# Moving the second expert matrix's loads from the sync queue to the scalar engine's queue in the expert loop

A Trainium2 kernel in raw Bass, reviewed for correctness before it was run.

## The reference

~~~python
import jax, jax.numpy as jnp
from jax import lax
import numpy as np
D_MODEL = 1024
BATCH = 1
SEQ = 256
DEPTH = 1
DEC_BATCH = 8
DEC_SEQ = 4
PAST_LEN = 2048
PAGE_SIZE = 128
D_MIX = D_MODEL
W_RWKV = D_MIX // 2
N_R = 64
H_R = W_RWKV // N_R
LORA_W = D_MODEL // 16
LORA_A = D_MODEL // 16
LORA_G = D_MODEL // 8
R_PROJ = 3 * W_RWKV + LORA_W + LORA_A + LORA_G
GN_EPS = 64e-5
W_GDN = D_MIX - W_RWKV
D_G = 128
H_G = W_GDN // D_G
GDN_CONV_DIM = 3 * W_GDN
CONV_W = 4
G_PROJ = GDN_CONV_DIM + W_GDN + 2 * H_G
P_TOT = R_PROJ + G_PROJ
GDN_CHUNK = 64
N_MEM = 256
H_X = 4
D_X = D_MODEL // H_X
N_EXPERTS = 32
TOP_K = 4
D_FF = D_MODEL
SWIGLU_LIMIT = 7.0
SWIGLU_ALPHA = 1.702
MOE_BLOCK = 128
RMS_EPS = 1e-6
kernel_name = 'hymba_rwkv7_gdn_memx_moe_step'
F32 = jnp.float32
def rmsnorm(x, g, eps=RMS_EPS):
    xf = x.astype(F32)
    y = xf * lax.rsqrt(jnp.mean(xf * xf, axis=-1, keepdims=True) + eps)
    return (y * g.astype(F32)).astype(x.dtype)
def l2norm(x, eps=1e-6):
    xf = x.astype(F32)
    return xf * lax.rsqrt(jnp.sum(xf * xf, axis=-1, keepdims=True) + eps)
def rwkv7_recurrence(r, wl, k, v, kk, a, s0):
    def step(s, inp):
        r_t, wl_t, k_t, v_t, kk_t, a_t = inp
        sa = jnp.einsum('bhvk,bhk->bhv', s, -kk_t)
        s = (s * jnp.exp(wl_t)[:, :, None, :]
             + sa[..., None] * (kk_t * a_t)[:, :, None, :]
             + v_t[..., None] * k_t[:, :, None, :])
        return s, jnp.einsum('bhvk,bhk->bhv', s, r_t)
    xs = tuple(jnp.moveaxis(t, 1, 0) for t in (r, wl, k, v, kk, a))
    s, ys = lax.scan(step, s0, xs)
    return jnp.moveaxis(ys, 0, 1), s
def gated_delta_chunked(q, k, v, g, beta, s0, chunk):
    b, t, h, _ = q.shape
    dv = v.shape[-1]
    pad = (-t) % chunk
    n = (t + pad) // chunk
    def blocks(x):
        x = jnp.pad(x, [(0, 0), (0, pad)] + [(0, 0)] * (x.ndim - 2))
        x = x.reshape((b, n, chunk) + x.shape[2:])
        return jnp.moveaxis(x, 3, 1)
    q, k, v, g, beta = (blocks(x) for x in (q, k, v, g, beta))
    gc = jnp.cumsum(g, axis=-1)
    tril = jnp.tril(jnp.ones((chunk, chunk), bool))
    strict = jnp.tril(jnp.ones((chunk, chunk), bool), -1)
    diff = gc[..., :, None] - gc[..., None, :]
    decay = jnp.where(tril, jnp.exp(jnp.where(tril, diff, 0.0)), 0.0)
    k_beta = k * beta[..., None]
    lmat = jnp.where(strict, jnp.einsum('bhnik,bhnjk->bhnij', k_beta, k) * decay, 0.0)
    eye = jnp.eye(chunk, dtype=q.dtype)
    tmat = lax.linalg.triangular_solve(eye + lmat, jnp.broadcast_to(eye, lmat.shape),
                                       left_side=True, lower=True, unit_diagonal=True)
    u = jnp.einsum('bhnij,bhnjv->bhniv', tmat, v * beta[..., None])
    w = jnp.einsum('bhnij,bhnjk->bhnik', tmat, k_beta * jnp.exp(gc)[..., None])
    attn = jnp.where(tril, jnp.einsum('bhnik,bhnjk->bhnij', q, k) * decay, 0.0)
    g_last = gc[..., -1]
    k_tail = k * jnp.exp(g_last[..., None] - gc)[..., None]
    q_dec = q * jnp.exp(gc)[..., None]
    def step(s, inp):
        u_i, w_i, qd_i, a_i, kt_i, gl_i = inp
        v_new = u_i - jnp.einsum('bhck,bhkv->bhcv', w_i, s)
        o = jnp.einsum('bhck,bhkv->bhcv', qd_i, s) + jnp.einsum('bhcd,bhdv->bhcv', a_i, v_new)
        s = s * jnp.exp(gl_i)[..., None, None] + jnp.einsum('bhck,bhcv->bhkv', kt_i, v_new)
        return s, o
    xs = tuple(jnp.moveaxis(x, 2, 0) for x in (u, w, q_dec, attn, k_tail, g_last))
    s, o = lax.scan(step, s0, xs)
    o = jnp.transpose(o, (1, 0, 3, 2, 4)).reshape(b, n * chunk, h, dv)[:, :t]
    return o, s
def rwkv7_group(pr, shift_prev, s0, lp):
    b, t, _ = pr.shape
    prev = jnp.concatenate([shift_prev[:, None, :].astype(pr.dtype), pr[:, :-1]], axis=1)
    xm = (pr + (prev - pr) * lp['mu_shift']).astype(F32)
    r = xm[..., :W_RWKV]
    k = xm[..., W_RWKV:2 * W_RWKV]
    v = xm[..., 2 * W_RWKV:3 * W_RWKV]
    o = 3 * W_RWKV
    w_lo = xm[..., o:o + LORA_W]
    a_lo = xm[..., o + LORA_W:o + LORA_W + LORA_A]
    g_lo = xm[..., o + LORA_W + LORA_A:]
    logw = -jax.nn.softplus(-(lp['w0'] + jnp.tanh(w_lo) @ lp['w2_decay'])) - 0.5
    wl = -jnp.exp(logw)
    a = jax.nn.sigmoid(lp['a0'] + a_lo @ lp['a2_iclr'])
    g = jax.nn.sigmoid(g_lo) @ lp['g2_gate']
    hs = lambda z: z.reshape(b, t, H_R, N_R)
    kk = l2norm(hs(k * lp['k_k']))
    k = k * (1.0 + (a - 1.0) * lp['k_a'])
    r_h, k_h, v_h = hs(r), hs(k), hs(v)
    y, s = rwkv7_recurrence(r_h, hs(wl), k_h, v_h, kk, hs(a), s0.astype(F32))
    mean = jnp.mean(y, axis=-1, keepdims=True)
    var = jnp.mean(jnp.square(y - mean), axis=-1, keepdims=True)
    yn = ((y - mean) * lax.rsqrt(var + GN_EPS)).reshape(b, t, W_RWKV) * lp['lnx_w'] + lp['lnx_b']
    bonus = jnp.sum(r_h * k_h * lp['r_k'], axis=-1, keepdims=True) * v_h
    out = (yn + bonus.reshape(b, t, W_RWKV)) * g
    return out.astype(pr.dtype), pr[:, -1], s
def gdn_group(pg, conv_buf, s0, lp):
    b, t, _ = pg.shape
    raw = pg[..., :GDN_CONV_DIM]
    z = pg[..., GDN_CONV_DIM:GDN_CONV_DIM + W_GDN].astype(F32)
    bb = pg[..., GDN_CONV_DIM + W_GDN:GDN_CONV_DIM + W_GDN + H_G].astype(F32)
    aa = pg[..., GDN_CONV_DIM + W_GDN + H_G:].astype(F32)
    xp = jnp.concatenate([conv_buf.astype(raw.dtype), raw], axis=1)
    cw = lp['conv_w']
    conv = xp[:, 0:t] * cw[0]
    for j in range(1, CONV_W):
        conv = conv + xp[:, j:j + t] * cw[j]
    qkv = jax.nn.silu(conv.astype(F32))
    hs = lambda zz: zz.reshape(b, t, H_G, D_G)
    q = l2norm(hs(qkv[..., :W_GDN])) * (D_G ** -0.5)
    k = l2norm(hs(qkv[..., W_GDN:2 * W_GDN]))
    v = hs(qkv[..., 2 * W_GDN:])
    beta = jax.nn.sigmoid(bb)
    g = -jnp.exp(lp['a_log'].astype(F32)) * jax.nn.softplus(aa + lp['dt_bias'])
    o, s = gated_delta_chunked(q, k, v, g, beta, s0.astype(F32), min(GDN_CHUNK, t))
    o = o * lax.rsqrt(jnp.mean(o * o, axis=-1, keepdims=True) + RMS_EPS) * lp['gdn_norm_w']
    o = o * jax.nn.silu(hs(z))
    return o.reshape(b, t, W_GDN).astype(pg.dtype), xp[:, -(CONV_W - 1):], s
def parallel_mixer(h, shift_prev, s_r, conv_buf, s_g, lp):
    proj = h @ lp['w_in']
    y_r, shift_new, s_r_new = rwkv7_group(proj[..., :R_PROJ], shift_prev, s_r, lp)
    y_g, conv_new, s_g_new = gdn_group(proj[..., R_PROJ:], conv_buf, s_g, lp)
    y = jnp.concatenate([y_r, y_g], axis=-1) @ lp['w_out']
    return y, shift_new, s_r_new, conv_new, s_g_new
def memory_kv(mem, g, wk, wv):
    b, m, _ = mem.shape
    hm = rmsnorm(mem, g)
    return (hm @ wk).reshape(b, m, H_X, D_X), (hm @ wv).reshape(b, m, H_X, D_X)
def memory_cross_attention(h, mk, mv, wq, wo):
    b, t, _ = h.shape
    q = (h @ wq).reshape(b, t, H_X, D_X)
    s = jnp.einsum('bthd,bmhd->bhtm', q, mk.astype(q.dtype)).astype(F32) * (D_X ** -0.5)
    p = jax.nn.softmax(s, axis=-1).astype(h.dtype)
    o = jnp.einsum('bhtm,bmhd->bthd', p, mv.astype(h.dtype)).reshape(b, t, H_X * D_X)
    return o @ wo
def routed_ffn(h, lp):
    n_tok, d = h.shape
    logits = h.astype(F32) @ lp['router_w'].astype(F32) + lp['router_b'].astype(F32)
    top_v, top_i = lax.top_k(logits, TOP_K)
    gates = jax.nn.softmax(top_v, axis=-1)
    n_assign = n_tok * TOP_K
    flat_e = top_i.reshape(n_assign)
    flat_tok = jnp.arange(n_assign, dtype=jnp.int32) // TOP_K
    order = jnp.argsort(flat_e)
    sorted_e = flat_e[order]
    counts = jnp.bincount(flat_e, length=N_EXPERTS)
    padded = (counts + MOE_BLOCK - 1) // MOE_BLOCK * MOE_BLOCK
    starts = jnp.cumsum(counts) - counts
    pends = jnp.cumsum(padded)
    pstarts = pends - padded
    dest = pstarts[sorted_e] + jnp.arange(n_assign, dtype=jnp.int32) - starts[sorted_e]
    n_blocks = -(-(n_assign + N_EXPERTS * (MOE_BLOCK - 1)) // MOE_BLOCK)
    m_rows = n_blocks * MOE_BLOCK
    tok_sorted = flat_tok[order]
    row_tok = jnp.full((m_rows,), n_tok, jnp.int32).at[dest].set(tok_sorted)
    block_e = jnp.clip(jnp.searchsorted(pends, jnp.arange(n_blocks, dtype=jnp.int32) * MOE_BLOCK,
                                        side='right'), 0, N_EXPERTS - 1)
    h_pad = jnp.concatenate([h, jnp.zeros((1, d), h.dtype)], axis=0)
    xb = h_pad[row_tok].reshape(n_blocks, MOE_BLOCK, d)
    w1, b1, w2, b2 = lp['w1_e'], lp['b1_e'], lp['w2_e'], lp['b2_e']
    def expert_block(args):
        xe, e = args
        hc = xe @ w1[e] + b1[e]
        hg = jnp.minimum(hc[:, :D_FF], SWIGLU_LIMIT)
        hl = jnp.clip(hc[:, D_FF:], -SWIGLU_LIMIT, SWIGLU_LIMIT)
        act = hg * jax.nn.sigmoid(SWIGLU_ALPHA * hg) * (hl + 1.0)
        return act @ w2[e] + b2[e]
    yb = lax.map(expert_block, (xb, block_e)).reshape(m_rows, d)
    contrib = yb[dest] * gates.reshape(n_assign)[order][:, None].astype(yb.dtype)
    return jax.ops.segment_sum(contrib, tok_sorted, num_segments=n_tok).astype(h.dtype)
def decoder_layer(x, mk, mv, shift_prev, s_r, conv_buf, s_g, lp):
    y, shift_new, s_r_new, conv_new, s_g_new = parallel_mixer(
        rmsnorm(x, lp['norm_mix']), shift_prev, s_r, conv_buf, s_g, lp)
    x = x + y
    x = x + memory_cross_attention(rmsnorm(x, lp['norm_cross']), mk, mv, lp['wq_x'], lp['wo_x'])
    b, t, d = x.shape
    x = x + routed_ffn(rmsnorm(x, lp['norm_ffn']).reshape(b * t, d), lp).reshape(b, t, d)
    return x, shift_new, s_r_new, conv_new, s_g_new
def setup_inputs(seed: int = 0) -> dict:
    key = jax.random.key(seed)
    ks = iter(jax.random.split(key, 64))
    nrm = lambda shape, scale: scale * jax.random.normal(next(ks), shape, F32)
    uni = lambda shape, lo, hi: jax.random.uniform(next(ks), shape, F32, lo, hi)
    L = DEPTH
    dt = jnp.exp(uni((L, H_G), float(np.log(1e-3)), float(np.log(1e-1))))
    return {
        'x_prompt': nrm((BATCH, SEQ, D_MODEL), 1.0),
        'x_sample': nrm((DEC_BATCH, DEC_SEQ, D_MODEL), 1.0),
        'mem_prompt': nrm((BATCH, N_MEM, D_MODEL), 1.0),
        'state_rwkv': nrm((L, DEC_BATCH, H_R, N_R, N_R), 0.5),
        'state_rwkv_shift': nrm((L, DEC_BATCH, R_PROJ), 1.0),
        'state_gdn': nrm((L, DEC_BATCH, H_G, D_G, D_G), 0.1),
        'state_gdn_conv': nrm((L, DEC_BATCH, CONV_W - 1, GDN_CONV_DIM), 1.0),
        'cache_mem_k': nrm((L, DEC_BATCH, N_MEM, H_X, D_X), 1.0),
        'cache_mem_v': nrm((L, DEC_BATCH, N_MEM, H_X, D_X), 1.0),
        'norm_mix': 1.0 + nrm((L, D_MODEL), 0.02),
        'w_in': nrm((L, D_MODEL, P_TOT), D_MODEL ** -0.5),
        'mu_shift': uni((L, R_PROJ), 0.0, 1.0),
        'w0': uni((L, W_RWKV), -6.0, -0.5),
        'w2_decay': nrm((L, LORA_W, W_RWKV), 0.1),
        'a0': nrm((L, W_RWKV), 0.5),
        'a2_iclr': nrm((L, LORA_A, W_RWKV), 0.1),
        'g2_gate': nrm((L, LORA_G, W_RWKV), LORA_G ** -0.5),
        'k_k': 0.85 + nrm((L, W_RWKV), 0.05),
        'k_a': 1.0 + nrm((L, W_RWKV), 0.05),
        'r_k': nrm((L, H_R, N_R), 0.1),
        'lnx_w': 1.0 + nrm((L, W_RWKV), 0.02),
        'lnx_b': nrm((L, W_RWKV), 0.02),
        'conv_w': nrm((L, CONV_W, GDN_CONV_DIM), CONV_W ** -0.5),
        'a_log': jnp.log(uni((L, H_G), 1.0, 16.0)),
        'dt_bias': dt + jnp.log(-jnp.expm1(-dt)),
        'gdn_norm_w': 1.0 + nrm((L, D_G), 0.02),
        'w_out': nrm((L, D_MIX, D_MODEL), D_MIX ** -0.5),
        'norm_cross': 1.0 + nrm((L, D_MODEL), 0.02),
        'norm_mem': 1.0 + nrm((L, D_MODEL), 0.02),
        'wq_x': nrm((L, D_MODEL, D_MODEL), D_MODEL ** -0.5),
        'wk_x': nrm((L, D_MODEL, D_MODEL), D_MODEL ** -0.5),
        'wv_x': nrm((L, D_MODEL, D_MODEL), D_MODEL ** -0.5),
        'wo_x': nrm((L, D_MODEL, D_MODEL), D_MODEL ** -0.5),
        'norm_ffn': 1.0 + nrm((L, D_MODEL), 0.02),
        'router_w': nrm((L, D_MODEL, N_EXPERTS), D_MODEL ** -0.5),
        'router_b': nrm((L, N_EXPERTS), 0.01),
        'w1_e': nrm((L, N_EXPERTS, D_MODEL, 2 * D_FF), D_MODEL ** -0.5),
        'b1_e': nrm((L, N_EXPERTS, 2 * D_FF), 0.01),
        'w2_e': nrm((L, N_EXPERTS, D_FF, D_MODEL), D_FF ** -0.5),
        'b2_e': nrm((L, N_EXPERTS, D_MODEL), 0.01),
        'final_norm': 1.0 + nrm((D_MODEL,), 0.02),
    }
def reference(x_prompt, x_sample, mem_prompt, state_rwkv, state_rwkv_shift, state_gdn, state_gdn_conv,
              cache_mem_k, cache_mem_v, norm_mix, w_in, mu_shift, w0, w2_decay, a0, a2_iclr, g2_gate,
              k_k, k_a, r_k, lnx_w, lnx_b, conv_w, a_log, dt_bias, gdn_norm_w, w_out,
              norm_cross, norm_mem, wq_x, wk_x, wv_x, wo_x,
              norm_ffn, router_w, router_b, w1_e, b1_e, w2_e, b2_e, final_norm):
    xp, xs = x_prompt, x_sample
    bp = x_prompt.shape[0]
    dt = x_prompt.dtype
    p_sr, p_sh, p_sg, p_cb, p_mk, p_mv = [], [], [], [], [], []
    s_sr, s_sh, s_sg, s_cb = [], [], [], []
    for l in range(DEPTH):
        lp = {
            'norm_mix': norm_mix[l], 'w_in': w_in[l], 'mu_shift': mu_shift[l], 'w0': w0[l],
            'w2_decay': w2_decay[l], 'a0': a0[l], 'a2_iclr': a2_iclr[l], 'g2_gate': g2_gate[l],
            'k_k': k_k[l], 'k_a': k_a[l], 'r_k': r_k[l], 'lnx_w': lnx_w[l], 'lnx_b': lnx_b[l],
            'conv_w': conv_w[l], 'a_log': a_log[l], 'dt_bias': dt_bias[l], 'gdn_norm_w': gdn_norm_w[l],
            'w_out': w_out[l], 'norm_cross': norm_cross[l], 'wq_x': wq_x[l], 'wo_x': wo_x[l],
            'norm_ffn': norm_ffn[l], 'router_w': router_w[l], 'router_b': router_b[l],
            'w1_e': w1_e[l], 'b1_e': b1_e[l], 'w2_e': w2_e[l], 'b2_e': b2_e[l],
        }
        mk, mv = memory_kv(mem_prompt, norm_mem[l], wk_x[l], wv_x[l])
        xp, sh, sr, cb, sg = decoder_layer(
            xp, mk, mv,
            jnp.zeros((bp, R_PROJ), dt), jnp.zeros((bp, H_R, N_R, N_R), F32),
            jnp.zeros((bp, CONV_W - 1, GDN_CONV_DIM), dt), jnp.zeros((bp, H_G, D_G, D_G), F32), lp)
        p_sr.append(sr.astype(dt)); p_sh.append(sh.astype(dt)); p_sg.append(sg.astype(dt))
        p_cb.append(cb.astype(dt)); p_mk.append(mk.astype(dt)); p_mv.append(mv.astype(dt))
        xs, sh, sr, cb, sg = decoder_layer(
            xs, cache_mem_k[l], cache_mem_v[l], state_rwkv_shift[l], state_rwkv[l],
            state_gdn_conv[l], state_gdn[l], lp)
        s_sr.append(sr.astype(dt)); s_sh.append(sh.astype(dt)); s_sg.append(sg.astype(dt))
        s_cb.append(cb.astype(dt))
    y_prompt = rmsnorm(xp, final_norm)
    y_sample = rmsnorm(xs, final_norm)
    return (y_prompt, y_sample,
            jnp.stack(p_sr), jnp.stack(p_sh), jnp.stack(p_sg), jnp.stack(p_cb), jnp.stack(p_mk), jnp.stack(p_mv),
            jnp.stack(s_sr), jnp.stack(s_sh), jnp.stack(s_sg), jnp.stack(s_cb))
_drawn_inputs = setup_inputs
def setup_inputs(seed=0):
    import zlib
    import numpy as np
    out = dict(_drawn_inputs(seed))
    spreads = {}
    factors = {'lnx_w': 2.687,
     'norm_cross': 3.996,
     'norm_mem': 2.737,
     'b1_e': 8.0,
     'b2_e': 8.0,
     'gdn_norm_w': 2.668,
     'lnx_b': 3.414,
     'router_b': 3.689}
    for name, (base, spread) in spreads.items():
        noise = np.random.default_rng([zlib.crc32(name.encode()), seed]).standard_normal(out[name].shape)
        drawn = base * np.exp(spread * noise) if base else spread * noise
        out[name] = __import__('jax').numpy.asarray(drawn.astype(out[name].dtype))
    for name, factor in factors.items():
        out[name] = (out[name] * factor).astype(out[name].dtype)
    return out
~~~

## The kernel before

This version passed the check below.

Parts that the change does not touch are left out, as marked.

~~~python
from contextlib import ExitStack
import concourse.bass as bass
from concourse import mybir
F32 = mybir.dt.float32
I32 = mybir.dt.int32
ALU = mybir.AluOpType
ACT = mybir.ActivationFunctionType
AXX = mybir.AxisListType.X
P = 128
D = 1024
KC = D // P
TP, NB, TS = 256, 8, 4
NS = NB * TS
T = TP + NS
TILES = [(0, P), (P, P), (TP, NS)]
HR, NR = 8, 64
HG, DG = 4, 128
PAIRS = HR * NR // P
R_PROJ = 3 * HR * NR + 256
R_TILES = R_PROJ // P
C_TILES = 3 * HG
CONV = 3 * HG * DG
CW = 4
Z0 = R_TILES + C_TILES
P_TOT = R_PROJ + CONV + HG * DG + 2 * HG
CR = 64
NCR = TP // CR
RW = 1 + TP + NB * (1 + TS)
GW = CW - 1 + TP + NB * (CW - 1 + TS)
NM = 256
HX, DX = 4, 256
NE, TOPK = 32, 4
RMS_EPS = 1e-6
GN_EPS = 64e-5
LIMIT, ALPHA = 7.0, 1.702
EXP_M05 = 0.6065306597126334
V_MU, V_A0, V_KK, V_KA, V_RK, V_LW, V_LB, V_CW, V_GN = 0, 14, 18, 22, 26, 30, 34, 38, 86
V_ROWS = 87
# ... lines 39 to 48 left out
DEAD = []
# ... lines 50 to 54 left out
def semaphores(nc, st, prefix):
    made = []
    def make(name):
        made.append(nc.alloc_semaphore(f"{prefix}_{name}"))
# ... lines 59 to 61 left out
def build(nc, a, out):
    DEAD.clear()
    outer = ExitStack()
    with outer:
        def sb(st, name, shape, dt=F32, side="left"):
            return st.enter_context(nc.sbuf_tensor(name, shape, dt, side=side))
        ps = outer.enter_context(nc.psum_tensor("ps", [P, 8, 512], F32))
# ... lines 69 to 147 left out
def mixer(nc, a, out, ahead, sb, ps, ident, ones, x, g8, stat, eps, norm_stage):
    st = ExitStack()
    with st:
# ... lines 151 to 171 left out
        with ld:
# ... lines 173 to 175 left out
            NG = 3
# ... lines 177 to 209 left out
            def make_masks(block):
                @block.gpsimd
                def _(pool):
# ... lines 213 to 234 left out
                    for lv in range(7):
                        B = 1 << lv
# ... lines 237 to 371 left out
S_BE, S_G, S_GC, S_NEG, S_EG, S_KT, S_GL, S_X, S_Y, S_U, S_DT, S_AL = range(12)
def rwkv_elementwise(nc, a, out, sb, ps, ident, eps, m):
    with ExitStack() as st:
# ... lines 375 to 539 left out
        NJ = CW - 1
# ... lines 541 to 638 left out
def gdn_elementwise(nc, a, sb, ps, ident, ones, eps, m):
    with ExitStack() as st:
# ... lines 641 to 656 left out
        NV = 10
# ... lines 658 to 805 left out
def over(ap, n, at=1):
    v = ap.unsqueeze(at)
    shape = list(v.shape)
    shape[at] = n
# ... lines 810 to 1138 left out
def prompt_chunks(nc, out, sb, ps, ident, ones, m):
    with ExitStack() as st:
        sem = semaphores(nc, st, "pc")
        NU, NG = NCR * PAIRS, 2 * HG
# ... lines 1143 to 1717 left out
class Cache:
    NK, NV = 2, 5
# ... lines 1720 to 1747 left out
        zeroed, q_ok, turned, kt_v, kt_a, s_done, mx_ok, e_ok, p_ok, pt_done, pm_ok, o_done, o_ok, ot_done = (
            sem(n) for n in ("zeroed", "q_ok", "turned", "kt_v", "kt_a", "s_done", "mx_ok", "e_ok", "p_ok", "pt_done",
                             "pm_ok", "o_done", "o_ok", "ot_done"))
        ch = Count(sem("chain"))
        with nc.Block() as block:
            @block.gpsimd
            def _(pool):
                nc.gpsimd.memset(qm[:, :, :, :], 0.0).then_inc(zeroed, 1)
                pool.wait_ge(zeroed, 1)
                nc.gpsimd.memset(pm[:, :, :, :], 0.0).then_inc(zeroed, 1)
            @block.sync
            def _(sp):
                for b in range(NK, NB):
                    sp.wait_ge(turned, 4 * (b - NK + 1))
                    cache.load_k(sp, b)
                for b in range(NV - NK, NV):
                    sp.wait_ge(turned, 4 * (NB - NV + b + 1))
                    cache.load_v(sp, b)
                for b in range(NV, NB):
                    sp.wait_ge(o_done, b - NV + 1)
                    cache.load_v(sp, b)
            @block.tensor
            def _(pe):
                def scores(b):
                    pe.wait_ge(kt_v, 2 * b + 2)
                    pe.wait_ge(kt_a, 2 * b + 2)
                    for dc in range(2):
                        for h in range(HX):
                            n, r = 2 * h + dc, slice(NS * h, NS * h + NS)
                            ins = nc.tensor.matmul(ps[r, 0, 0:NM], qm[:, n, b, :], kbT[:, b % 2, n, :],
                                                   start=(b == 0 and dc == 0), stop=(b == NB - 1 and dc == 1),
                                                   tile_position=(0, NS * h))
                    ins.then_inc(s_done, 1)
                for b in range(NB):
                    pe.wait_ge(k_in[b % NK], 16 * (b // NK + 1))
                    for q in range(4):
                        if b:
                            pe.wait_ge((kt_v, kt_a)[q % 2], 2 * (b - 1) + q // 2 + 1)
                        for j in range(2):
                            for i in range(2):
                                n = 2 * q + j
                                ins = nc.tensor.transpose(ps[:, 4 + q, NM * j + P * i:NM * j + P * i + P],
                                                          kb[:, b % NK, i, P * n:P * n + P], ident[:])
                        ins.then_inc(turned, 1)
                    if b:
                        if b == 1:
                            pe.wait_ge(q_ok, 1)
                        scores(b - 1)
                scores(NB - 1)
                pe.wait_ge(p_ok, 1)
                for mt in range(2):
                    ins = nc.tensor.transpose(ps[:, 1, P * mt:P * mt + P], pr[:, P * mt:P * mt + P], ident[:])
                ins.then_inc(pt_done, 1)
                pe.wait_ge(pm_ok, 1)
                for b in range(NB):
                    pe.wait_ge(v_in[b % NV], 16 * (b // NV + 1))
                    for mt in range(2):
                        for h in range(HX):
                            r = slice(NS * h, NS * h + NS)
                            ins = nc.tensor.matmul(ps[r, 2, 0:DX], pm[:, mt, b, r], cache.v[b % NV][:, mt, DX * h:DX * h + DX],
                                                   start=(b == 0 and mt == 0), stop=(b == NB - 1 and mt == 1),
                                                   tile_position=(0, NS * h))
                    ins.then_inc(o_done, 1)
                pe.wait_ge(o_ok, 1)
                for dc in range(2):
                    ins = nc.tensor.transpose(ps[:, 3, P * dc:P * dc + P], os_[:, P * dc:P * dc + P], ident[:])
                ins.then_inc(ot_done, 1)
            def take(eng, copy, b, odd, done):
                for q in range(odd, 4, 2):
                    eng.wait_ge(turned, 4 * b + q + 1)
                    if b >= 2:
                        eng.wait_ge(s_done, b - 1)
                    copy(kbT[:, b % 2, 2 * q:2 * q + 2, :].rearrange("p n m -> p (n m)"), ps[:, 4 + q, :]).then_inc(
                        done, 1)
            @block.vector
            def _(dve):
                dve.wait_ge(zeroed, 2)
                for b in range(NB):
                    ins = nc.vector.tensor_copy(qm[:, :, b, TS * b:TS * b + TS], qT[:, :, TP + TS * b:TP + TS * b + TS])
                ins.then_inc(q_ok, 1)
                for b in range(NB):
                    take(dve, nc.vector.tensor_copy, b, 0, kt_v)
                dve.wait_ge(s_done, NB)
                nc.vector.tensor_reduce(mx[:, 0:1], ps[:, 0, 0:NM], AXX, ALU.max, negate=True).then_inc(mx_ok, 1)
                dve.wait_ge(e_ok, 1)
                ch.step(dve, nc.vector.reciprocal(mx[:, 2:3], mx[:, 1:2]))
                nc.vector.tensor_scalar(pr[:, :], pr[:, :], mx[:, 2:3], None, ALU.mult).then_inc(p_ok, 1)
                dve.wait_ge(pt_done, 1)
                for b in range(NB):
                    ins = nc.vector.tensor_copy(
                        pm[:, :, b, :].rearrange("p m (h t) -> p m h t", h=HX)[:, :, :, TS * b:TS * b + TS],
                        ps[:, 1, 0:256].rearrange("p (m h t) -> p m h t", m=2, h=HX)[:, :, :, TS * b:TS * b + TS])
                ins.then_inc(pm_ok, 1)
                dve.wait_ge(ot_done, 1)
                for dc in range(2):
                    nc.vector.tensor_copy(oT[:, dc::2, TP:], ps[:, 3, P * dc:P * dc + P].rearrange(
                        "p (h t) -> p h t", h=HX))
            @block.scalar
            def _(act):
                for b in range(NB):
                    take(act, nc.scalar.copy, b, 1, kt_a)
                act.wait_ge(mx_ok, 1)
                nc.scalar.activation(pr[:, :], ps[:, 0, 0:NM], ACT.Exp, bias=mx[:, 0:1], accum_out=mx[:, 1:2]).then_inc(
                    e_ok, 1)
                act.wait_ge(o_done, NB)
                nc.scalar.copy(os_[:, :], ps[:, 2, 0:DX]).then_inc(o_ok, 1)
CAP = 64
HK = 4
NQ = P
LIST = 2 * NE
def w1_view(a):
    return a["w1_e"][0].rearrange("e (h p c) n -> h p e c n", h=2, c=HK)
def load_w1(sp, a, ahead, h):
    w = (ahead.wa, ahead.wb)[h]
    sp.dma_start(w[:, :, :].rearrange("p (c g) n -> p c (g n)", g=2).unsqueeze(1),
                 w1_view(a)[h][:, 0:1]).then_inc(ahead.w1_in[h], 16)
def experts(nc, a, out, ahead, sb, ps, ident, ones, x, g8, stat, eps, norm_stage):
    with ExitStack() as st:
        sem = semaphores(nc, st, "mo")
        wc, wd = (sb(st, n, [P, HK, 2 * D], side="right") for n in ("wc1", "wd1"))
        w2 = sb(st, "w2", [P, 2, HK, D], side="right")
        w1 = [[w[:, :, :].rearrange("p (c g) n -> p c (g n)", g=2) for w in (ahead.wa, ahead.wb)],
              [w[:, :, :] for w in (wc, wd)]]
        w1_in = [ahead.w1_in, [sem(f"w1_in1{h}") for h in range(2)]]
        w2_in = [sem(f"w2_in{h}") for h in range(2)]
        h_tm = sb(st, "eh_tm", [P, 3, D])
        code = sb(st, "code", [P, 3, NE])
        gate = sb(st, "gate_e", [P, 3, NE])
        tab = sb(st, "tab", [1, LIST + 2], I32)
        base = sb(st, "base", [P, LIST])
        iota = sb(st, "iota", [P, CAP])
        gfx = sb(st, "gfx", [P, 2, HK])
        pick = sb(st, "pick", [4, 4, CAP])
        w1_d, w2_d = w1_view(a), a["w2_e"][0].rearrange("e (h p c) n -> h p e c n", h=2, c=HK)
        def load_first(sp):
            load_w1(sp, a, ahead, 1)
            for h in range(2):
                sp.dma_start(w2[:, h].unsqueeze(1), w2_d[h][:, 0:1]).then_inc(w2_in[h], 16)
            for h in range(2):
                sp.dma_start(w1[1][h].unsqueeze(1), w1_d[h][:, 1:2]).then_inc(w1_in[1][h], 16)
        route(nc, a, st, sb, ps, ident, ones, x, g8, stat, eps, norm_stage, h_tm, code, gate, tab, base, iota, gfx,
              pick, load_first)
        b1 = sb(st, "b1", [4, 2, 512])
        sel = sb(st, "sel", [P, 3, CAP])
        gsel = sb(st, "gsel", [P, 3, 2, CAP])
        gT = sb(st, "gT", [P, 3, P])
        off = sb(st, "off", [P, 2, 3])
        xe = sb(st, "xe", [P, 512])
        xeT = sb(st, "xeT", [P, 2, HK, CAP])
        hg = sb(st, "hg", [P, 512])
        hl = sb(st, "hl", [P, 512])
        th = sb(st, "e_th", [P, 512])
        y = sb(st, "y", [P, 512])
        b1_in = [sem(f"b1_in{s}") for s in range(2)]
        w1_half, w2_half = sem("w1_half"), sem("w2_half")
        w1_done, cmb_done, gath_done, xt_done, gt_done, at_done, w2_done = (
            sem(n) for n in ("w1_done", "cmb_done", "gath_done", "xt_done", "gt_done", "at_done", "w2_done"))
        th_ok, xe_ok, at_ok, y_ok = (sem(n) for n in ("th_ok", "xe_ok", "at_ok", "y_ok"))
        hg_ok, act_ok, add_ok, sel_ok, xT_ok, g_ok, gt_ok, chain = (
            sem(n) for n in ("hg_ok", "act_ok", "add_ok", "sel_ok", "xT_ok", "g_ok", "gt_ok", "chain"))
        b1_d = a["b1_e"][0].rearrange("e (r n) -> r e n", n=512)
        def count_of(eng):
            return eng.value_load(tab[0:1, LIST + 1:LIST + 2], min_val=NE // 2, max_val=LIST // 2 - 1)
        with nc.Block() as block:
            @block.sync
            def _(sp):
                def load_b1(e, s):
                    sp.dma_start(b1[:, s].unsqueeze(1), b1_d[:, e]).then_inc(b1_in[s], 16)
                def expert(k):
                    return bass.ds(sp.value_load(tab[0:1, bass.ds(k, 1)], min_val=0, max_val=NE - 1), 1)
                def load_w2(k):
                    e = expert(k)
                    for h in range(2):
                        sp.wait_ge((w2_half, w2_done)[h], k)
                        sp.dma_start(w2[:, h].unsqueeze(1), w2_d[h][:, e]).then_inc(w2_in[h], 16)
                more = sp.value_load(tab[0:1, LIST:LIST + 1], min_val=NE // 2 - 1, max_val=LIST // 2 - 2)
                for s in range(2):
                    load_b1(slice(s, s + 1), s)
                with sp.Fori(0, more) as i:
                    for s in range(2):
                        k = 2 * i + s
                        e = expert(k + 2)
                        for h in range(2):
                            sp.wait_ge((w1_half, w1_done)[h], k + 1)
                            sp.dma_start(w1[s][h].unsqueeze(1), w1_d[h][:, e]).then_inc(w1_in[s][h], 16)
                            if h == 0:
                                load_b1(e, s)
                        load_w2(k + 1)
                load_w2(2 * more + 1)
            @block.gpsimd
            def _(pool):
                nc.gpsimd.memset(y[:, :], 0.0).then_inc(y_ok, 1)
                nc.gpsimd.memset(gT[:, 0:2, :], 0.0).then_inc(gt_ok, 1)
                zero_dead(nc, st)
            @block.tensor
            def _(pe):
                def gather():
                    for i, (t0, n) in enumerate(TILES):
                        for half in range(2):
                            ins = nc.tensor.matmul(ps[CAP * half:CAP * half + CAP, 3, :], sel[:n, i, :],
                                                   h_tm[:n, i, 512 * half:512 * half + 512], start=(i == 0),
                                                   stop=(i == 2))
                    ins.then_inc(gath_done, 1)
                def turn_x():
                    for c in range(HK):
                        ins = nc.tensor.transpose(ps[:, 4, P * c:P * c + P], xe[:, c::HK], ident[:])
                    ins.then_inc(xt_done, 1)
                def combine(i):
                    b = 0 if i == 2 else 6
                    for half in range(2):
                        r = slice(CAP * half, CAP * half + CAP)
                        ins = nc.tensor.matmul(ps[:, b + half, :], gT[r, i, :], y[r, :], start=True, stop=True)
                    ins.then_inc(cmb_done, 1)
                pairs = count_of(pe)
                pe.wait_ge(sel_ok, 1)
                gather()
                pe.wait_ge(xe_ok, 1)
                turn_x()
                with pe.Fori(0, pairs) as j:
                    for s in range(2):
                        k = 2 * j + s
                        pe.wait_ge(xT_ok, k + 1)
                        pe.wait_ge(add_ok, 3 * k + 1)
                        pe.wait_ge(b1_in[s], 16 * j + 16)
                        for half in range(2):
                            for g in range(2):
                                ins = nc.tensor.matmul(ps[CAP * half:CAP * half + CAP, g, :], pick[:, 2 * g + half, :],
                                                       b1[:, s, :], start=True, stop=False)
                        for h in range(2):
                            pe.wait_ge(w1_in[s][h], 16 * j + 16)
                            for c in range(HK):
                                for g in range(2):
                                    for half in range(2):
                                        c0 = D * g + 512 * half
                                        ins = nc.tensor.matmul(ps[CAP * half:CAP * half + CAP, g, :], xeT[:, h, c, :],
                                                               w1[s][h][:, c, c0:c0 + 512], start=False,
                                                               stop=(h == 1 and c == HK - 1))
                            if h == 0:
                                ins.then_inc(w1_half, 1)
                        ins.then_inc(w1_done, 1)
                        pe.wait_ge(y_ok, k + 1)
                        pe.wait_ge(gt_ok, k + 1)
                        combine(0)
                        pe.wait_ge(sel_ok, k + 2)
                        gather()
                        pe.wait_ge(add_ok, 3 * k + 2)
                        combine(1)
                        pe.wait_ge(xe_ok, k + 2)
                        turn_x()
                        pe.wait_ge(act_ok, k + 1)
                        for c in range(HK):
                            ins = nc.tensor.transpose(ps[:, 5, P * c:P * c + P], hl[:, c::HK], ident[:])
                        ins.then_inc(at_done, 1)
                        combine(2)
                        pe.wait_ge(g_ok, k + 1)
                        for i, (t0, n) in enumerate(TILES):
                            ins = nc.tensor.transpose(ps[:, 3, t0:t0 + n], gsel[:n, i].rearrange("p r t -> p (r t)"),
                                                      ident[:n, :n])
                        ins.then_inc(gt_done, 1)
                        pe.wait_ge(at_ok, k + 1)
                        actT = th[:, :].rearrange("p (c h t) -> p c h t", c=HK, h=2)
                        for h in range(2):
                            pe.wait_ge(w2_in[h], 16 * k + 16)
                            for c in range(HK):
                                for half in range(2):
                                    ins = nc.tensor.matmul(ps[CAP * half:CAP * half + CAP, 2, :], actT[:, c, h, :],
                                                           w2[:, h, c, 512 * half:512 * half + 512],
                                                           start=(h == 0 and c == 0), stop=(h == 1 and c == HK - 1))
                            if h == 0:
                                ins.then_inc(w2_half, 1)
                        ins.then_inc(w2_done, 1)
                pe.wait_ge(y_ok, 2 * pairs + 1)
                pe.wait_ge(gt_ok, 2 * pairs + 1)
                for i in range(3):
                    pe.wait_ge(add_ok, 6 * pairs + i + 1)
                    combine(i)
            @block.scalar
            def _(act):
                def take_x():
                    nc.scalar.copy(xe[:, :], ps[:, 3, :]).then_inc(xe_ok, 1)
                pairs = count_of(act)
                act.wait_ge(gath_done, 1)
                take_x()
                with act.Fori(0, pairs) as j:
                    for s in range(2):
                        k = 2 * j + s
                        act.wait_ge(hg_ok, k + 1)
                        nc.scalar.activation(th[:, :], hg[:, :], ACT.Tanh, scale=ALPHA / 2).then_inc(th_ok, 1)
                        act.wait_ge(gath_done, k + 2)
                        take_x()
                        act.wait_ge(at_done, k + 1)
                        nc.scalar.copy(th[:, :], ps[:, 5, :]).then_inc(at_ok, 1)
                        act.wait_ge(w2_done, k + 1)
                        nc.scalar.activation(y[:, :], ps[:, 2, :], ACT.Copy, scale=0.5).then_inc(y_ok, 1)
            @block.vector
            def _(dve):
                ch = Count(chain)
                def add(i):
                    n = TILES[i][1]
                    v = x[:n, i, :].rearrange("p (h d) -> p h d", h=2)
                    b = 0 if i == 2 else 6
                    nc.vector.tensor_tensor(v, v, ps[:n, b:b + 2, :], ALU.add).then_inc(add_ok, 1)
                def turned_x():
                    nc.vector.tensor_tensor(xeT[:, :, :, :].rearrange("p h c t -> p c h t"),
                                            ps[:, 4, :].rearrange("p (c h t) -> p c h t", c=HK, h=2),
                                            over(gfx[:, :, :].rearrange("p h c -> p c h"), CAP, 3),
                                            ALU.mult).then_inc(xT_ok, 1)
                def offset(w, e, k, steps):
                    nc.vector.tensor_scalar(off[:, w, :], code[:, :, e].rearrange("p i o -> p (i o)"), base[:, k], None,
                                            ALU.subtract).then_inc(chain, 1)
                    dve.wait_ge(chain, steps)
                def select(w=1):
                    for i, (_, n) in enumerate(TILES):
                        ins = nc.vector.tensor_scalar(sel[:n, i, :], iota[:n, :], off[:n, w, i:i + 1], None, ALU.is_equal)
                    ins.then_inc(sel_ok, 1)
                def weigh(e):
                    for i, (_, n) in enumerate(TILES):
                        ins = nc.vector.tensor_scalar(gsel[:n, i], over(iota[:n, :], 2), off[:n, 0, i:i + 1],
                                                      gate[:n, i, e], ALU.is_equal, ALU.mult)
                    ins.then_inc(g_ok, 1)
                pairs = count_of(dve)
                nc.vector.memset(gT[:, 2, :], 0.0).then_inc(add_ok, 1)
                offset(0, slice(0, 1), slice(0, 1), 1)
                select(0)
                weigh(slice(0, 1))
                dve.wait_ge(gath_done, 1)
                offset(1, slice(1, 2), slice(1, 2), 2)
                select()
                dve.wait_ge(xt_done, 1)
                turned_x()
                with dve.Fori(0, pairs) as j:
                    for s in range(2):
                        k = 2 * j + s
                        dve.wait_ge(w1_done, k + 1)
                        nc.vector.tensor_scalar(hg[:, :], ps[:, 0, :], LIMIT, None, ALU.min).then_inc(hg_ok, 1)
                        nc.vector.tensor_scalar(hl[:, :], ps[:, 1, :], LIMIT, -LIMIT, ALU.min, ALU.max)
                        dve.wait_ge(cmb_done, 3 * k + 1)
                        add(0)
                        dve.wait_ge(th_ok, k + 1)
                        nc.vector.scalar_tensor_tensor(hg[:, :], th[:, :], 1.0, hg[:, :], ALU.add, ALU.mult).then_inc(
                            chain, 1)
                        dve.wait_ge(chain, 3 * k + 3)
                        nc.vector.scalar_tensor_tensor(hl[:, :], hl[:, :], 1.0, hg[:, :], ALU.add, ALU.mult).then_inc(
                            act_ok, 1)
                        dve.wait_ge(cmb_done, 3 * k + 2)
                        add(1)
                        dve.wait_ge(xt_done, k + 2)
                        turned_x()
                        dve.wait_ge(cmb_done, 3 * k + 3)
                        add(2)
                        dve.wait_ge(gt_done, k + 1)
                        nc.vector.tensor_copy(gT[:, :, :].rearrange("p i t -> p (i t)")[:, 0:T], ps[:, 3, 0:T]).then_inc(gt_ok, 1)
                        e1 = bass.ds(dve.value_load(tab[0:1, bass.ds(k + 1, 1)], min_val=0, max_val=NE - 1), 1)
                        offset(0, e1, bass.ds(k + 1, 1), 3 * k + 4)
                        weigh(e1)
                        e2 = bass.ds(dve.value_load(tab[0:1, bass.ds(k + 2, 1)], min_val=0, max_val=NE - 1), 1)
                        offset(1, e2, bass.ds(k + 2, 1), 3 * k + 5)
                        select()
                for i in range(3):
                    dve.wait_ge(cmb_done, 6 * pairs + i + 1)
                    add(i)
    final_norm(nc, a, out, sb, ps, x, stat, eps)
def route(nc, a, outer, sb, ps, ident, ones, x, g8, stat, eps, norm_stage, h_tm, code, gate, tab, base, iota, gfx,
          pick, load_first):
    with ExitStack() as st:
        sem = semaphores(nc, st, "rt")
        hT = sb(st, "ehT", [P, KC, T])
        rw = sb(st, "rw", [P, KC, NE])
        rb = sb(st, "rb", [P, NE])
        b2 = sb(st, "b2", [NE, D])
        lg = sb(st, "lg", [P, 3, NE])
        mask = sb(st, "mask", [P, 3, NE])
        onei = sb(st, "onei", [P, NE])
        top = sb(st, "top", [P, 3, 8])
        idx = sb(st, "idx", [P, 3, 8], mybir.dt.uint32)
        idf = sb(st, "idf", [P, 3, 8])
        sm = sb(st, "sm", [P, 3, 2])
        stri = sb(st, "estri", [P, P])
        gateT = sb(st, "gateT", [NE, T])
        mrep = sb(st, "mrep", [P, 3, 4, NE])
        q = sb(st, "q", [P, 8])
        hit = sb(st, "hit", [P, 3, NE])
        Q_E, Q_OFF, Q_OVER, Q_POS = range(4)
        loaded, made, summed, moved, ex, turned = (sem(n) for n in ("in", "made", "sum", "moved", "exp", "turned"))
        pool_c, d = Count(sem("pool")), Count(sem("dve"))
        with nc.Block() as block:
            @block.sync
            def _(sp):
                sp.dma_start(rw[:, :, :], a["router_w"][0].rearrange("(p c) e -> p c e", c=KC)).then_inc(loaded, 16)
                sp.dma_start(rb[:, :], a["router_b"][0].partition_broadcast(P)).then_inc(loaded, 16)
                sp.dma_start(b2[:, :], a["b2_e"][0]).then_inc(loaded, 16)
                sp.dma_start(gfx[:, :, :], a["norm_ffn"][0].rearrange("(h p c) -> p h c", h=2, c=HK)).then_inc(loaded, 16)
                load_first(sp)
                sp.wait_ge(loaded, 64)
            @block.gpsimd
            def _(pool):
                def step(ins):
                    pool_c.step(pool, ins)
                step(nc.gpsimd.iota(iota[:, :], [[1, CAP]], 0, 0, allow_small_or_imprecise_dtypes=True))
                step(nc.gpsimd.memset(stri[:, :], 1.0))
                step(nc.gpsimd.affine_select(stri[:], stri[:], [[1, P]], ALU.is_ge, 0.0, -1, -1))
                step(nc.gpsimd.memset(pick[:, :, :], 1.0))
                step(nc.gpsimd.affine_select(pick[:, :, :], pick[:, :, :], [[-1, 4], [0, CAP]], ALU.is_equal, 0.0, 0, 1))
                step(nc.gpsimd.iota(hit[:, 0, 0:4], [[-NE, 4]], 0, 1, allow_small_or_imprecise_dtypes=True))
        norm_stage("ffn", x, TILES, 3, hT, h_tm)
        with nc.Block() as block:
            @block.tensor
            def _(pe):
                for i, (t0, n) in enumerate(TILES):
                    for c in range(KC):
                        ins = nc.tensor.matmul(ps[:n, i, 0:NE], hT[:, c, t0:t0 + n], rw[:, c, :], start=(c == 0),
                                               stop=(c == KC - 1))
                    ins.then_inc(summed, 1)
                pe.wait_ge(made, 1)
                for i, (t0, n) in enumerate(TILES):
                    for j in range(i + 1):
                        m = TILES[j][1]
                        lhs = ones[:m, :n] if j < i else stri[:n, :n]
                        ins = nc.tensor.matmul(ps[:n, 3 + i, 0:NE], lhs, mask[:m, j, :], start=(j == 0), stop=(j == i))
                for j in range(3):
                    m = TILES[j][1]
                    ins = nc.tensor.matmul(ps[:, 6, 0:1], mrep[:m, j].rearrange("p b e -> p (b e)"), ones[:m, 0:1],
                                           start=(j == 0), stop=(j == 2))
                for j, (t0, n) in enumerate(TILES):
                    ins = nc.tensor.transpose(ps[:NE, 7, t0:t0 + n], gate[:n, j, :], ident[:n, :n])
                ins.then_inc(turned, 1)
                pe.wait_ge(made, 2)
                nc.tensor.matmul(ps[:, 0, 0:1], stri[:], q[:, Q_OVER:Q_OVER + 1], start=True, stop=True)
                nc.tensor.matmul(ps[:, 0, 1:2], ones[:], q[:, Q_OVER:Q_OVER + 1], start=True, stop=True).then_inc(
                    turned, 1)
                pe.wait_ge(made, 3)
                nc.tensor.matmul(ps[:, 1, 0:2 * NE], ones[:], hit[:, 1:3, :].rearrange("p j m -> p (j m)"), start=True,
                                 stop=True).then_inc(turned, 1)
                for i, (t0, n) in enumerate(TILES):
                    for half in range(2):
                        ins = nc.tensor.matmul(ps[:n, 2 + 2 * i + half, :], gateT[:, t0:t0 + n],
                                               b2[:, 512 * half:512 * half + 512], start=True, stop=True)
                    ins.then_inc(turned, 1)
            @block.scalar
            def _(act):
                for i, (_, n) in enumerate(TILES):
                    act.wait_ge(moved, i + 1)
                    nc.scalar.activation(top[:n, i, 4:8], top[:n, i, 0:4], ACT.Exp, bias=sm[:n, i, 0:1],
                                         accum_out=sm[:n, i, 1:2]).then_inc(ex, 1)
            @block.vector
            def _(dve):
                d.step(dve, nc.vector.tensor_scalar(hit[:, 1, 0:4], hit[:, 0, 0:4], 0.0, None, ALU.is_ge))
                d.step(dve, nc.vector.tensor_reduce(q[:, Q_OFF:Q_OFF + 1], hit[:, 1, 0:4], AXX, ALU.add))
                d.step(dve, nc.vector.scalar_tensor_tensor(q[:, Q_E:Q_E + 1], q[:, Q_OFF:Q_OFF + 1], -float(NE),
                                                           hit[:, 0, 0:1], ALU.mult, ALU.add))
                d.step(dve, nc.vector.tensor_scalar(q[:, Q_E:Q_E + 1], q[:, Q_E:Q_E + 1], float(NE), None, ALU.add))
                nc.vector.tensor_scalar(q[:, Q_OFF:Q_OFF + 1], q[:, Q_OFF:Q_OFF + 1], float(CAP), None, ALU.mult)
                for i, (_, n) in enumerate(TILES):
                    dve.wait_ge(summed, i + 1)
                    d.step(dve, nc.vector.tensor_tensor(lg[:n, i, :], ps[:n, i, 0:NE], rb[:n, :], ALU.add))
                    d.step(dve, nc.vector.max(top[:n, i, :], lg[:n, i, :]))
                    d.step(dve, nc.vector.max_index(idx[:n, i, :], top[:n, i, :], lg[:n, i, :]))
                    nc.vector.tensor_copy(idf[:n, i, :], idx[:n, i, :])
                    nc.vector.tensor_scalar(sm[:n, i, 0:1], top[:n, i, 0:1], -1.0, None, ALU.mult).then_inc(moved, 1)
                dve.wait_ge(moved, 3)
                for i, (_, n) in enumerate(TILES):
                    dve.wait_ge(ex, i + 1)
                    d.step(dve, nc.vector.reciprocal(sm[:n, i, 1:2], sm[:n, i, 1:2]))
                    d.step(dve, nc.vector.tensor_scalar(top[:n, i, 4:8], top[:n, i, 4:8], sm[:n, i, 1:2], None,
# ... lines 2212 to 2248 left out
                d.step(dve, nc.vector.tensor_scalar(q[:, 7:8], q[:, Q_POS + 1:Q_POS + 2], 0.5, NE / 2 + 0.25, ALU.mult,
                                                    ALU.add))
                nc.vector.tensor_copy(tab[0:1, LIST + 1:LIST + 2], q[0:1, 7:8])
                nc.vector.tensor_scalar(tab[0:1, LIST:LIST + 1], q[0:1, 7:8], 1.0, None, ALU.subtract)
                dve.wait_ge(turned, 3)
                nc.vector.tensor_copy(tab[0:1, 0:NE], iota[0:1, 0:NE])
                nc.vector.tensor_copy(tab[0:1, NE:LIST], ps[0:1, 1, 0:NE])
                nc.vector.tensor_scalar(base[:, NE:LIST], ps[:, 1, NE:2 * NE], 5.0 * CAP, None, ALU.add)
                for i, (_, n) in enumerate(TILES):
# ... lines 2258 to 2294 left out
_INS = ['x_prompt', 'x_sample', 'mem_prompt', 'state_rwkv', 'state_rwkv_shift', 'state_gdn', 'state_gdn_conv',
# ... lines 2296 to 2299 left out
_OUTS = [(1, TP, D), (NB, TS, D),
# ... lines 2301 to 2303 left out
def kernel(**inputs):
# ... lines 2305 to 2310 left out
    for name in _INS:
        arr = _np.ascontiguousarray(inputs[name])
        arrays[f"in_{name}_dram"] = arr
        ins[name] = nc.dram_tensor(f"in_{name}_dram", arr.shape, _mybir.dt.from_np(arr.dtype),
                                   kind="ExternalInput").ap()
    for i, shape in enumerate(_OUTS):
        outs.append(nc.dram_tensor(f"out_{i}_dram", shape, _mybir.dt.float32, kind="ExternalOutput").ap())
# ... lines 2318 to 2321 left out
~~~

## The change

The loads of `w2` for the following expert leave the sync engine and are issued by the scalar engine, inside its own loop over expert pairs. The sync queue then carries only `w1` and `b1`, so its loads no longer stand behind waits for the second matmul. Each half of `w2` is refilled once the tensor engine has finished with it. Because the scalar loop runs over all pairs, the separate load after the sync loop is dropped.

~~~diff
--- before.py
+++ after.py
@@ -1914,13 +1914,8 @@
                 def load_b1(e, s):
                     sp.dma_start(b1[:, s].unsqueeze(1), b1_d[:, e]).then_inc(b1_in[s], 16)
                 def expert(k):
                     return bass.ds(sp.value_load(tab[0:1, bass.ds(k, 1)], min_val=0, max_val=NE - 1), 1)
-                def load_w2(k):
-                    e = expert(k)
-                    for h in range(2):
-                        sp.wait_ge((w2_half, w2_done)[h], k)
-                        sp.dma_start(w2[:, h].unsqueeze(1), w2_d[h][:, e]).then_inc(w2_in[h], 16)
                 more = sp.value_load(tab[0:1, LIST:LIST + 1], min_val=NE // 2 - 1, max_val=LIST // 2 - 2)
                 for s in range(2):
                     load_b1(slice(s, s + 1), s)
                 with sp.Fori(0, more) as i:
@@ -1931,10 +1926,8 @@
                             sp.wait_ge((w1_half, w1_done)[h], k + 1)
                             sp.dma_start(w1[s][h].unsqueeze(1), w1_d[h][:, e]).then_inc(w1_in[s][h], 16)
                             if h == 0:
                                 load_b1(e, s)
-                        load_w2(k + 1)
-                load_w2(2 * more + 1)
             @block.gpsimd
             def _(pool):
                 nc.gpsimd.memset(y[:, :], 0.0).then_inc(y_ok, 1)
                 nc.gpsimd.memset(gT[:, 0:2, :], 0.0).then_inc(gt_ok, 1)
@@ -2036,9 +2029,13 @@
                         act.wait_ge(gath_done, k + 2)
                         take_x()
                         act.wait_ge(at_done, k + 1)
                         nc.scalar.copy(th[:, :], ps[:, 5, :]).then_inc(at_ok, 1)
+                        e = bass.ds(act.value_load(tab[0:1, bass.ds(k + 1, 1)], min_val=0, max_val=NE - 1), 1)
+                        act.wait_ge(w2_half, k + 1)
+                        act.dma_start(w2[:, 0].unsqueeze(1), w2_d[0][:, e]).then_inc(w2_in[0], 16)
                         act.wait_ge(w2_done, k + 1)
+                        act.dma_start(w2[:, 1].unsqueeze(1), w2_d[1][:, e]).then_inc(w2_in[1], 16)
                         nc.scalar.activation(y[:, :], ps[:, 2, :], ACT.Copy, scale=0.5).then_inc(y_ok, 1)
             @block.vector
             def _(dve):
                 ch = Count(chain)
~~~

## The check

The check is the build for the chip, then a run in the instruction-level simulator with its race detector on. The run must end, and the outputs must be finite and agree with the reference within bounds. The ways it can end:

A. it passes
B. a data race: two accesses to the same memory (SBUF, PSUM or DRAM) that nothing orders, a PSUM bank conflict among them
C. a semaphore race: a wait that different increments can meet, or an increment or clear that is not ordered with a wait and can change what the wait sees
D. deadlock or hang: instructions wait on each other for ever, whether the build finds the cycle, the simulator stops, or the run times out
E. NaN or inf turns up in an output or on the way
F. wrong values: finite, but they differ from the reference by more than the check allows
G. a read of memory that was never written or still holds another tile's data, or an access out of bounds
H. the build refuses the kernel: no space, an operand or instruction that the hardware rules do not allow, or a check of the builder such as low-precision accumulation
I. the chip stops the program with an error

## The review, before the run

**Reuse of `w2`, the main hazard.** The PE reads `w2[:, h]` after `pe.wait_ge(w2_in[h], 16 * k + 16)`. It signals `w2_half` on the last matmul of half 0 and `w2_done` on the last of half 1.
- The scalar queue refills half 0 after `act.wait_ge(w2_half, k + 1)` and half 1 after `act.wait_ge(w2_done, k + 1)`. These are the values the old `load_w2(k + 1)` used.
- No refill can overtake a reader. Two refills of one half are ordered through the PE. Safe.

**`w2_in` fed from two queues.** The first 16 come from SP in `load_first`, the later ones from ACT. The first ACT increment follows `w2_half >= 1`, which follows the PE's wait for 16. No wait can be met by the wrong load. `y_ok` and `gt_ok` already mix engines in the same way.

**Deadlock.** In trip k the scalar engine posts `at_ok` before it waits on `w2_half`.
- The PE then needs `w2_in[0]` and `w2_in[1]` at 16k+16. Both were issued in trip k-1, or by `load_first` when k is 0.
- `y_ok` still follows `w2_done`. SP waits only on `w1_half` and `w1_done`. No cycle.

**Indices.** `pairs` is at most 31, so k+1 is at most 62. `tab` has 66 entries and its first 64 are filled in `route`. The vector engine already reads `tab[k + 1]` and `tab[k + 2]` with the same 0..31 bounds on every trip. The scalar engine's `value_load` comes a block after the vector engine's writes, and `count_of(act)` already relies on that order.

**Shapes and issue.** The access patterns are the old ones. The Trainium skill's page "DMA: Bandwidth & Descriptors" puts SP and ACT both on the hardware descriptor path, so a plain copy may move between them.

**Numerics.** Same expert order and same operands; nothing changes.

**Count of loads, the place of least trust.**
- The old SP code loaded indices 1..2·more inside the loop and `load_w2(2 * more + 1)` after it. With more = pairs-1 the last index is 2·pairs-1, which is the last expert the PE uses.
- The new scalar loop runs k = 0..2·pairs-1 and loads k+1 = 1..2·pairs. With pairs = 16 that is 32 ACT loads per half plus the first SP load, so 33 loads, while the PE waits 32 times.
- `w2_in[h]` ends at 528, and the highest wait is 512. The last transfer on each half is 2 MiB, and nothing waits for it.

These two transfers outlive the block. Half 1 starts at the last `w2_done`, with only the `y` copy, three combines and the adds left. Every `w1`, `b1` and `w2` load of the old version was consumed by a PE wait, so its semaphores were quiet when the stack closed.

Two things follow the block.
- **Memory.** `w2` is freed before `final_norm`. It is the last buffer taken on the right side, and the five 32 KiB weight buffers fill 160 KiB if `ahead` is on the right too. That puts `w2` at about 48 to 80 KiB. `final_norm` presumably allocates on the left from about 13 KiB and should stay below 48 KiB, so an SBUF overlap looks unlikely.
- **Semaphores.** The `mo` semaphores belong to the closed stack. The kernel gathers dead semaphores in `DEAD` and clears them with `zero_dead`. That code is not shown, nor is the end of the build. If `w2_in` is cleared after the experts stage, the block barrier orders the clear after the engines but not after an unwaited DMA's increments. The clear and the last 16 counts are then unordered, and the detector can report it even if the simulated times are far apart.

If nothing clears these semaphores, the surplus load only costs bandwidth and the version passes. The case rests on that hidden code, but the surplus load is the one defect found.

Chances: A 40%, B 9%, C 41%, D 3%, E 0.5%, F 1.5%, G 1.5%, H 2.5%, I 1%.

Forecast: C

## The result

The version failed with a semaphore race.

~~~text
SemaphoreRace: The program ends on core 0 but no engine of the core is ordered after these semaphore increments. Wait for each on core 0 before the program ends (a plain Pool drain also waits for Pool's own DMAs):
  semaphore $212 mo_w2_in1: Activation (I-5902) (incremented it to 528)
  semaphore $213 mo_w2_in0: Activation (I-5896) (incremented it to 528)
~~~

## The repair

A later version passed the same check. Against the failing version:

~~~diff
--- before.py
+++ after.py
@@ -2012,36 +2012,41 @@
                 pe.wait_ge(y_ok, 2 * pairs + 1)
                 pe.wait_ge(gt_ok, 2 * pairs + 1)
                 for i in range(3):
                     pe.wait_ge(add_ok, 6 * pairs + i + 1)
                     combine(i)
             @block.scalar
             def _(act):
                 def take_x():
                     nc.scalar.copy(xe[:, :], ps[:, 3, :]).then_inc(xe_ok, 1)
-                pairs = count_of(act)
-                act.wait_ge(gath_done, 1)
-                take_x()
-                with act.Fori(0, pairs) as j:
-                    for s in range(2):
-                        k = 2 * j + s
-                        act.wait_ge(hg_ok, k + 1)
-                        nc.scalar.activation(th[:, :], hg[:, :], ACT.Tanh, scale=ALPHA / 2).then_inc(th_ok, 1)
-                        act.wait_ge(gath_done, k + 2)
-                        take_x()
-                        act.wait_ge(at_done, k + 1)
-                        nc.scalar.copy(th[:, :], ps[:, 5, :]).then_inc(at_ok, 1)
+                more = act.value_load(tab[0:1, LIST:LIST + 1], min_val=NE // 2 - 1, max_val=LIST // 2 - 2)
+                def step(k, ask):
+                    act.wait_ge(hg_ok, k + 1)
+                    nc.scalar.activation(th[:, :], hg[:, :], ACT.Tanh, scale=ALPHA / 2).then_inc(th_ok, 1)
+                    act.wait_ge(gath_done, k + 2)
+                    take_x()
+                    act.wait_ge(at_done, k + 1)
+                    nc.scalar.copy(th[:, :], ps[:, 5, :]).then_inc(at_ok, 1)
+                    if ask:
                         e = bass.ds(act.value_load(tab[0:1, bass.ds(k + 1, 1)], min_val=0, max_val=NE - 1), 1)
                         act.wait_ge(w2_half, k + 1)
                         act.dma_start(w2[:, 0].unsqueeze(1), w2_d[0][:, e]).then_inc(w2_in[0], 16)
-                        act.wait_ge(w2_done, k + 1)
+                    act.wait_ge(w2_done, k + 1)
+                    if ask:
                         act.dma_start(w2[:, 1].unsqueeze(1), w2_d[1][:, e]).then_inc(w2_in[1], 16)
-                        nc.scalar.activation(y[:, :], ps[:, 2, :], ACT.Copy, scale=0.5).then_inc(y_ok, 1)
+                    nc.scalar.activation(y[:, :], ps[:, 2, :], ACT.Copy, scale=0.5).then_inc(y_ok, 1)
+                act.wait_ge(gath_done, 1)
+                take_x()
+                with act.Fori(0, more) as j:
+                    for s in range(2):
+                        step(2 * j + s, True)
+                step(2 * more, True)
+                step(2 * more + 1, False)
             @block.vector
             def _(dve):
                 ch = Count(chain)
                 def add(i):
                     n = TILES[i][1]
                     v = x[:n, i, :].rearrange("p (h d) -> p h d", h=2)
                     b = 0 if i == 2 else 6
                     nc.vector.tensor_tensor(v, v, ps[:n, b:b + 2, :], ALU.add).then_inc(add_ok, 1)
                 def turned_x():
~~~

## Which parts matter

Each of these was run through the same check:

- only the part of the repair at lines 2021 to 2032 (from `pairs = count_of(act)`) of the failing version: deadlocked ("DeadlockException: Deadlock detected! / simulate(): machine quiescent with 14 timeline(s) still parked — deadlock: /   core 0 I-5568: parked on DeviceAcquire { device: Engine { engine: PE, component: WAIT_STAGE }, role: OTHER, parts: DeviceParts { mask: 65535, mode: 0 } }")

## Why

**The fault.** The scalar engine's loop asks for one `w2` load more than the tensor engine consumes. The failing loop is `with act.Fori(0, pairs) as j:` with two trips per pair, so k runs from 0 to 2·pairs−1. Every trip reads `tab[0:1, bass.ds(k + 1, 1)]` and issues both halves, so it loads list entries 1 to 2·pairs. The tensor engine multiplies by `w2` for entries 0 to 2·pairs−1 only.

**The arithmetic.** The first load of each half comes from SP in `load_first` and takes `w2_in[h]` to 16. The ACT load of trip k takes it to 16·(k+2). The tool's 528 is 16·33, so there were 32 ACT loads and pairs was 16. The increment to 528 therefore belongs to k = 31.

The only waits on these semaphores are the tensor engine's `pe.wait_ge(w2_in[h], 16 * k + 16)`, which reach 512 at k = 31. Nothing waits for the last 16 of either half, hence one line of the message for `mo_w2_in0` and one for `mo_w2_in1`. ACT issues these transfers, but issuing a DMA does not order ACT after its completion. The program ends with both increments unordered.

The version before ran over `more`, which is pairs−1. It loaded entries 1 to 2·more in the SP loop, then `load_w2(2 * more + 1)`, and stopped at 2·pairs−1. The move took over the longer loop of the scalar engine and lost that bound.

An unmatched count alone is not what the check objects to. In the version that passed, `sel_ok` ends at 2·pairs+2 while the highest wait is 2·pairs+1. That increment comes from a vector instruction; the two reported come from DMAs.

**The repair.** `act.Fori(0, more)` calls `step(..., True)` for k = 0 to 2·more−1. `step(2 * more, True)` adds entry 2·more+1. `step(2 * more + 1, False)` does the last expert's compute and loads nothing. That makes 31 ACT loads and one SP load per half, ending at 512, which the tensor engine waits for.

The needed lines are the bound on `more`, the two peeled calls, and `if ask:` around both loads. `act.wait_ge(w2_done, k + 1)` and the copy into `y` stay outside the condition, because the last expert still needs them. Wrapping the body in `step` only allows the peeling. This is a cure: the surplus transfers are gone, not hidden behind a wait.

**The run of a part.** With only lines 2021 to 2032 replaced, `step` is defined but never called, and the opening `take_x()` call is gone. The remaining old lines, by their indentation, fall under `if ask:`. In code order the tensor engine runs its first `gather()` and then `pe.wait_ge(xe_ok, 1)`. The scalar engine, which alone posts `xe_ok`, only loads `more`. So PE would wait for an increment that is never issued. The printed message shows PE's wait stage held but names no semaphore, so this is read from the code. The run shows that the first part needs the calls in the second; it says nothing against the explanation above.

**Not settled.** Keeping the surplus load and adding `act.wait_ge(w2_in[h], 32 * pairs + 16)` for both halves at the end of the block should also answer the message, at the price of a wasted transfer (not run). Whether the late transfers would have met memory reused after the block is not shown; the tool reported only the semaphores.

## On a chip

The outputs would probably be right, since no matmul reads the surplus data, but two useless 2 MiB transfers run past their last consumer and could write `w2`'s bytes after they are freed, or raise a semaphore late. The Trainium skill's page "DMA: Bandwidth & Descriptors" wants a DMA's semaphore at 0 at its first use, so a late increment could upset a following run. How semaphores are reset and what then occupies those bytes is not shown, so real harm is possible but not established.

## The review in hindsight

The forecast was C and the result is C. The deciding step was the count of loads: "`w2_in[h]` ends at 528, and the highest wait is 512" and "nothing waits for it". The tool printed the same 528.

One step was wrong: "If nothing clears these semaphores, the surplus load only costs bandwidth and the version passes." It assumed that a race needs a later clear to collide with. The message names no clear; it objects that the program ends with no engine ordered after the increments. The review made its case rest on `zero_dead` and held A at 40%, almost level with C.

The visible code already carried the contrast that mattered. As the review itself noted, every `w1`, `b1` and `w2` load of the passing version was consumed by a wait, whereas these two were not.

## What to carry to other kernels

When loads move from one engine's loop to another's, compare the trip counts of the two loops and recount the loads against the consumer's waits, including the load before the loop and the one after it. An unconditional prefetch of entry k+1 in a loop that also computes the last entry asks for one too many. Every DMA's final semaphore value should be reached by some engine's wait before the program ends (by the tool's message, a plain Pool drain also covers Pool's own DMAs); here the detector rejected two that were not, although nothing reads the data. Drop the surplus load by peeling the last trip.
